# A change to a kernel

A Trainium2 kernel in Tile. Each change is traced through the code before it is run; then its result is given, and at the end why.

## The inputs

From the reference program:

~~~python
D_MODEL = 1024
BATCH = 1
SEQ = 1024
DEPTH = 1
HEAD_DIM = 64
N_Q_HEADS = 8
N_KV_HEADS = 2
WINDOW = 128
ATT_BLOCK = 128
N_BUCKETS = 32
MAX_DISTANCE = 128
REC_HEADS = 4
REC_KEY_DIM = 128
REC_VAL_DIM = 128
REC_CHUNK = 64
D_FF = 2816
PLE_DIM = 256
EPS = 1e-6
ATT_Q_W = N_Q_HEADS * HEAD_DIM
ATT_KV_W = N_KV_HEADS * HEAD_DIM
REC_K_W = REC_HEADS * REC_KEY_DIM
REC_V_W = REC_HEADS * REC_VAL_DIM
IN_W = ATT_Q_W + 2 * ATT_KV_W + 2 * REC_K_W + 2 * REC_V_W + 2 * D_MODEL
kernel_name = "hybrid_swa_hgrn2_macaron_block"
_drawn_inputs = setup_inputs
def setup_inputs(seed: int = 0) -> dict:
    key = jax.random.key(seed)
    ks = jax.random.split(key, 24)
    f32 = jnp.float32
    def nrm(k, shape, scale):
        return jax.random.normal(k, shape, f32) * scale
    def gain(k, shape):
        return 1.0 + 0.05 * jax.random.normal(k, shape, f32)
    return {
        "x": nrm(ks[0], (BATCH, SEQ, D_MODEL), 1.0),
        "p": nrm(ks[1], (DEPTH, BATCH, SEQ, PLE_DIM), 1.0),
        "rel_bias": nrm(ks[2], (N_BUCKETS, N_Q_HEADS), 0.5),
        "lb_param": nrm(ks[3], (DEPTH + 1, REC_K_W), 1.0),
        "norm_ffn1": gain(ks[4], (DEPTH, D_MODEL)),
        "w_ffn1_in": nrm(ks[5], (DEPTH, D_MODEL, 2 * D_FF), D_MODEL ** -0.5),
        "w_ffn1_out": nrm(ks[6], (DEPTH, D_FF, D_MODEL), D_FF ** -0.5),
        "norm_mix": gain(ks[7], (DEPTH, D_MODEL)),
        "w_in": nrm(ks[8], (DEPTH, D_MODEL, IN_W), D_MODEL ** -0.5),
        "attn_sinks": nrm(ks[9], (DEPTH, N_Q_HEADS), 1.0),
        "rec_norm": gain(ks[10], (DEPTH, REC_VAL_DIM)),
        "w_att_proj": nrm(ks[11], (DEPTH, ATT_Q_W, D_MODEL), ATT_Q_W ** -0.5),
        "w_rec_proj": nrm(ks[12], (DEPTH, REC_V_W, D_MODEL), REC_V_W ** -0.5),
        "w_out": nrm(ks[13], (DEPTH, D_MODEL, D_MODEL), D_MODEL ** -0.5),
        "norm_ffn2": gain(ks[14], (DEPTH, D_MODEL)),
        "w_ffn2_in": nrm(ks[15], (DEPTH, D_MODEL, 2 * D_FF), D_MODEL ** -0.5),
        "w_ffn2_out": nrm(ks[16], (DEPTH, D_FF, D_MODEL), D_FF ** -0.5),
        "norm_ple": gain(ks[17], (DEPTH, D_MODEL)),
        "w_ple_gate": nrm(ks[18], (DEPTH, D_MODEL, D_MODEL), D_MODEL ** -0.5),
        "w_ple_proj": nrm(ks[19], (DEPTH, PLE_DIM, D_MODEL), PLE_DIM ** -0.5),
        "norm_final": gain(ks[20], (D_MODEL,)),
    }
def setup_inputs(seed=0):
    import zlib
    import numpy as np
    out = dict(_drawn_inputs(seed))
    spreads = {}
    factors = {'norm_ffn1': 2.678,
     'attn_sinks': 8.0,
     'rec_norm': 3.9,
     'norm_ffn2': 3.284,
     'norm_ple': 54.312,
     'rel_bias': 3.733}
    for name, (base, spread) in spreads.items():
        noise = np.random.default_rng([zlib.crc32(name.encode()), seed]).standard_normal(out[name].shape)
        drawn = base * np.exp(spread * noise) if base else spread * noise
        out[name] = __import__('jax').numpy.asarray(drawn.astype(out[name].dtype))
    for name, factor in factors.items():
        out[name] = (out[name] * factor).astype(out[name].dtype)
    return out
~~~

## The kernel

This version passes the check below. Parts that the changes do not touch are left out, as marked.

~~~python
from contextlib import ExitStack
import concourse.bass as bass
import concourse.tile as tile
from concourse import bass_utils, mybir
from concourse._compat import with_exitstack
F32 = mybir.dt.float32
F32R = mybir.dt.float32r
I32 = mybir.dt.int32
AF = mybir.ActivationFunctionType
ALU = mybir.AluOpType
AX = mybir.AxisListType
P = 128
T = 1024
HB = 512
D = 1024
DC = D // P
DFF = 2816
FC = DFF // P
PLE = 256
EPS = 1e-6
NEG = -1e30
ATT_SCALE = 64 ** -0.5
C_AQ, C_AK, C_AV, C_RQ, C_RF, C_RI, C_RG, C_GA, C_GB = 0, 512, 640, 768, 1280, 1792, 2304, 2816, 3840
NB = T // P
HALVES = (slice(0, HB), slice(HB, T))
R_FFN1, R_MIX, R_FFN2, R_PLE, R_FINAL, R_LB0, R_LB1, R_REC = 0, 8, 16, 24, 32, 40, 44, 48
N_ROWS = 49
class InOrder:
    def __init__(self, tc, engine):
        self.tc, self.engine = tc, engine
    def __getattr__(self, name):
        method = getattr(self.engine, name)
        def call(*args, **kwargs):
            return self.tc.keep_in_program_order(method(*args, **kwargs))
        return call
class Engines:
    def __init__(self, tc):
        self.tensor, self.sync, self.gpsimd = tc.nc.tensor, tc.nc.sync, tc.nc.gpsimd
        self.scalar, self.vector = InOrder(tc, tc.nc.scalar), InOrder(tc, tc.nc.vector)
@with_exitstack
def kernel_body(ctx: ExitStack, tc: tile.TileContext, x, p, rel_bias, lb_param, norm_ffn1, w_ffn1_in,
                      w_ffn1_out, norm_mix, w_in, attn_sinks, rec_norm, w_att_proj, w_rec_proj, w_out,
                      norm_ffn2, w_ffn2_in, w_ffn2_out, norm_ple, w_ple_gate, w_ple_proj, norm_final,
                      c_ident, c_onehot, c_negrow, c_levels, out):
    nc = Engines(tc)
    const = ctx.enter_context(tc.tile_pool(name="const", bufs=1))
    blk_pool = ctx.enter_context(tc.tile_pool(name="blk", bufs=38))
    stage = ctx.enter_context(tc.tile_pool(name="stage", bufs=3))
    wpool = ctx.enter_context(tc.tile_pool(name="wpool", bufs=7))
    scr_pool = ctx.enter_context(tc.tile_pool(name="scr", bufs=5))
    small = ctx.enter_context(tc.tile_pool(name="small", bufs=3))
    psum = ctx.enter_context(tc.tile_pool(name="psum", bufs=8, space=bass.MemoryType.PSUM))
    dram = ctx.enter_context(tc.tile_pool(name="dram", bufs=1, space=bass.MemoryType.DRAM))
    def blk(dt=F32, name="blk"):
        return blk_pool.tile([P, T], dt, name=name, tag="blk")
    def scr(name="scr"):
        return scr_pool.tile([P, HB], F32, name=name, tag="scr")
    def bank():
        return psum.tile([P, HB], F32, name="ps", tag="ps")
    def f32(t):
        return t.bitcast(F32)
    ident = const.tile([P, P], F32, name="ident")
    nc.sync.dma_start(ident, c_ident)
    levels = const.tile([P, 320], I32, name="levels")
    warm = const.tile([P, 1], F32, name="warm")
    nc.vector.memset(warm, 0.0)
    nc.scalar.activation(warm, warm, AF.Silu)
    def split(src, dt_hi, dt_lo, hi_eng=None, lo_eng=None):
        (hi_eng or nc.scalar.copy)(dt_hi, src)
        (lo_eng or nc.vector).tensor_sub(dt_lo, src, f32(dt_hi))
    GROUPS = (6, 6, 5, 5)
    PAIRED = (0, 4, 1, 5, 2, 6, 3, 7)
    PLAIN = 2
    def cols(w, c, n=P, k0=0, kc=DC):
        return w[k0 * P:(k0 + kc) * P, c:c + n].rearrange("(k p) c -> p k c", p=P)
    def load_cols(*a, **kw):
        return lambda raw: nc.sync.dma_start(raw.rearrange("p (k c) -> p k c", c=P), cols(*a, **kw))
    def load_aq(i):
        def load(raw):
            rv = raw.rearrange("p (k j c) -> p k j c", j=2, c=64)
            for j in range(2):
                nc.sync.dma_start(rv[:, :, j, :], cols(w_in[0], C_AQ + (4 * j + i) * 64, 64))
        return load
    def load_att_proj(c):
        def load(raw):
            for j in range(2):
                nc.sync.dma_start(
                    raw[64 * j:64 * j + 64, :].rearrange("p (k c) -> p k c", c=P),
                    w_att_proj[0, 256 * j:256 * j + 256, c * P:(c + 1) * P].rearrange("(k p) c -> p k c", p=64))
        return load
    def plan_ffn(n, w_up, w_down):
        f0 = 0
        for f in range(FC):
            yield f"gate{n}.{f}", DC, load_cols(w_up, f * P)
            yield f"up{n}.{f}", DC, load_cols(w_up, DFF + f * P)
        for gn in GROUPS:
            for c in range(DC):
                yield f"down{n}.{f0}.{c}", gn, load_cols(w_down, c * P, P, f0, gn)
            f0 += gn
    HEAD = (("ri", C_RI), ("rf", C_RF), ("rq", C_RQ), ("rg", C_RG))
    GATES = [f"g{n}{c}" for c in range(DC) for n in "ab"]
    MIX = ["av", "ak", "aq0", "aq1", *GATES[0:3], "aq2", *GATES[3:6], "aq3"]
    MIX += [f"{n}{hh}" for hh in range(4) for n, _ in HEAD] + GATES[6:]
    def plan_mix():
        c0 = {f"{n}{hh}": c + hh * P for hh in range(4) for n, c in HEAD}
        c0.update({f"g{n}{c}": (C_GA, C_GB)["ab".index(n)] + c * P for c in range(DC) for n in "ab"})
        c0.update({"av": C_AV, "ak": C_AK})
        for key in MIX:
            yield key, DC, load_aq(int(key[2])) if key[:2] == "aq" else load_cols(w_in[0], c0[key])
        for c in range(DC):
            yield f"pa{c}", 4, load_att_proj(c)
            yield f"pb{c}", 4, load_cols(w_rec_proj[0], c * P, P, 0, 4)
        for c in PAIRED:
            yield f"out{c}", DC, load_cols(w_out[0], c * P)
    def plan_ple():
        for r in range(2):
            for c in range(DC):
                yield f"ple{r}.{c}", DC, load_cols(w_ple_gate[0], c * P)
    plan = [*plan_ffn(1, w_ffn1_in[0], w_ffn1_out[0]), *plan_mix(), *plan_ffn(2, w_ffn2_in[0], w_ffn2_out[0]),
            *plan_ple()]
    raws, items, where = [], [], {}
    def plain(key):
        return int(key.split(".")[1]) < PLAIN
    for r, (key, _, _) in enumerate(plan):
        if key[:2] != "up" or plain(key):
            where[key] = len(items)
            items.append((r, key[:4] == "gate" and not plain(key)))
    prepared = [{} for _ in items]
    done = [0, 0]
    def load_to(r):
        while len(raws) < min(r, len(plan)):
            i = len(raws)
            raw = stage.tile([P, plan[i][1] * P], F32, name="wraw", tag="wraw")
            plan[i][2](raw)
            raws.append(raw)
    def parts(src, n, lo_eng=None):
        hi = wpool.tile([P, n], F32R, name="whi", tag="w")
        lo = wpool.tile([P, n], F32R, name="wlo", tag="w")
        split(src, hi, lo, lo_eng=lo_eng)
        return [(hi[:, i:i + HB], lo[:, i:i + HB]) for i in range(0, n, HB)] if n == T else (hi, lo)
    def columns_step(i, r):
        load_to(r + 3)
        n = plan[r][1] * P
        hi = wpool.tile([P, n], F32R, name="whi", tag="w")
        lo = wpool.tile([P, n], F32R, name="wlo", tag="w")
        split(raws[r], hi, lo, lo_eng=nc.gpsimd if plan[r][0][:3] == "ple" else None)
        raws[r] = None
        prepared[i]["w"] = hi, lo
    def halves_step(i, r, step):
        w = prepared[i]
        if step == 1:
            load_to(r + 3)
# ... lines 153 to 159 left out
        elif step == 3:
            s = blk(name="wsum")
            nc.vector.tensor_sub(s[:, 0:HB], raws[r][:, 0:HB], raws[r + 1][:, 0:HB])
            nc.vector.tensor_sub(s[:, HB:T], raws[r][:, HB:T], w.pop("s")[:, HB:T])
            w["S3"], w["S4"] = parts(s, T)
            raws[r] = None
            load_to(r + 4)
        else:
            t = wpool.tile([P, T], F32R, name="whl", tag="w")
            split(raws[r + 1][:, HB:T], t[:, 0:HB], t[:, HB:T])
            w["A22"] = t[:, 0:HB], t[:, HB:T]
            raws[r + 1] = None
            load_to(r + 5)
    def ensure(i, step=1):
        while done < [min(i, len(items) - 1), step] and done[0] < len(items):
            k, n = done
            r, halves = items[k]
            if n == (4 if halves else 1):
                if k == len(items) - 1:
                    return
                done[:] = [k + 1, 0]
                continue
            if halves:
                halves_step(k, r, n + 1)
            else:
                columns_step(k, r)
            done[1] = n + 1
    deferred = []
    def flush():
        while deferred:
            deferred.pop(0)()
    def weights(key):
        i = where[key]
        ensure(i)
        ensure(i + 1)
        flush()
        return prepared[i].pop("w")
    def passes(w, k, xs):
        wh = w[0][:, k * P:(k + 1) * P]
        wl = w[1][:, k * P:(k + 1) * P]
        return (wh, xs[k][0]), (wh, xs[k][1]), (wl, xs[k][0])
    side = []
    def side_step():
        if side:
            side[0][0] -= 1
            if side[0][0] == 0:
                side.pop(0)[1]()
    def gemm_steps(w, kc, xs, ps):
        for k in range(kc):
            for n, (wk, xk) in enumerate(passes(w, k, xs)):
                for b in range(2):
                    nc.tensor.matmul(ps[b], wk, xk[:, HALVES[b]], start=(k == 0 and n == 0),
                                     stop=(k == kc - 1 and n == 2))
            side_step()
            yield
    def product7(key, right, post, before={}):
        i = where[key]
        w = prepared[i]
        def step(n):
            for f in before.get(n, ()):
                f()
        def prod(ps, left, rt, first=True):
            wh, wl = w.pop(left)
            for k in range(4):
                xh, xl = right[k][rt]
                ks = slice(k * P, (k + 1) * P)
                for n, (a, b) in enumerate(((wh, xh), (wh, xl), (wl, xh))):
                    nc.tensor.matmul(ps, a[:, ks], b, start=first and k + n == 0, stop=k == 3 and n == 2,
                                     skip_group_check=not first)
                side_step()
        ensure(i, 2)
        step(1)
        a = bank()
        prod(a, "A11", "B11")
        flush()
        ensure(i, 3)
        step(2)
        b = bank()
# ... lines 238 to 244 left out
        nc.vector.tensor_add(u2, b, p1)
        ensure(i, 4)
        step(4)
        prod(a, "A12", "B21", first=False)
        u4 = scr("u4")
        nc.vector.tensor_add(u4, e, u2)
        ensure(i + 1, 1)
        step(5)
        g = bank()
# ... lines 254 to 258 left out
        post.c22(g, u4)
        ensure(i + 1, 2)
        step(7)
        prod(g, "A22", "T4", first=False)
        post.c12(f, u4)
        deferred.append(lambda: post.c21(g, u2))
    class Halves:
        def __init__(self):
            self.x, self.t = {}, {}
        def put(self, k, hi, lo):
            if k:
                h, l = blk(F32R, "xh"), blk(F32R, "xl")
                ts = [(h[:, sl], l[:, sl]) for sl in HALVES]
            else:
                ts = [(t[:, HALVES[0]], t[:, HALVES[1]]) for t in (blk(F32R, "xhl"), blk(F32R, "xhl2"))]
            for b, sl in enumerate(HALVES):
                hi(sl, ts[b][0])
            for b, sl in enumerate(HALVES):
                lo(sl, ts[b][1], f32(ts[b][0]))
                self.t[f"B{k + 1}{b + 1}"] = ts[b]
        def put_x(self, k):
            x = self.x[k]
            self.put(k, lambda sl, hi: nc.scalar.copy(hi, x[:, sl]),
                     lambda sl, lo, hi: nc.vector.tensor_sub(lo, x[:, sl], hi))
        def parts(self, src, a, b):
            hi, lo = blk(F32R, "xh"), blk(F32R, "xl")
            split(src, hi, lo)
            self.t[a], self.t[b] = [(hi[:, sl], lo[:, sl]) for sl in HALVES]
        def sums(self):
            be, bo = self.x.pop(0), self.x.pop(1)
            self.t13, self.t24 = t13, t24 = blk(name="xsum"), blk(name="xsum")
            nc.vector.tensor_sub(t13[:, 0:HB], be[:, HB:T], be[:, 0:HB])
            nc.vector.tensor_sub(t13[:, HB:T], bo[:, HB:T], be[:, HB:T])
            nc.vector.tensor_add(t24[:, 0:HB], t13[:, HB:T], be[:, 0:HB])
            nc.vector.tensor_sub(t24[:, HB:T], bo[:, 0:HB], t24[:, 0:HB])
        def p24(self):
            self.parts(self.t24, "T2", "T4")
            del self.t24
        def p13(self):
            self.parts(self.t13, "T1", "T3")
            del self.t13
        def all(self):
            self.sums()
            self.p24()
            self.p13()
        def __getitem__(self, n):
            return self.t[n]
    def product8(n, f, xt, order, before={}):
        def step(i):
            for a in before.get(i, ()):
                a()
        if f == 0:
            ensure(where[f"up{n}.{f}"])
        ws_ = [weights(f"gate{n}.{f}"), None]
        pg, pu = [bank(), bank()], [bank(), bank()]
        for i, c in enumerate(order):
            step(i)
            xs = [xt[c % 4][f"B{c // 4 + 1}{b + 1}"] for b in range(2)]
            for j, ps in enumerate((pg, pu)):
                if ws_[j] is None:
                    ws_[j] = weights(f"up{n}.{f}")
                wh, wl = (w[:, c * P:(c + 1) * P] for w in ws_[j])
                for m, (w, part) in enumerate(((wh, 0), (wh, 1), (wl, 0))):
                    for b in range(2):
                        nc.tensor.matmul(ps[b], w, xs[b][part], start=i == 0 and m == 0, stop=i == DC - 1 and m == 2)
                side_step()
        step(DC)
        return pg, pu
    def gemm(key, kc, xs):
        w = weights(key)
        ps = [bank(), bank()]
        for _ in gemm_steps(w, kc, xs, ps):
            pass
        return ps
    def sums(acc, nt=NB):
        v = small.tile([P, nt], F32, name="st_v", tag="st_v")
        for t0 in range(0, nt, 4):
            n = min(4, nt - t0)
            ps = bank()
            for t in range(n):
                nc.tensor.transpose(ps[:, t * P:(t + 1) * P], acc[:, (t0 + t) * P:(t0 + t + 1) * P], ident)
            nc.vector.tensor_reduce(v[:, t0:t0 + n], ps[:, 0:n * P].rearrange("p (t q) -> p t q", q=P), AX.X,
                                    ALU.add)
        return v
    def rsqrt_steps(v, n_feat, nt=NB):
        nc.vector.tensor_scalar(v, v, 1.0 / n_feat, EPS, ALU.mult, ALU.add)
        bits = small.tile([P, nt], I32, name="st_b", tag="st_b")
        nc.vector.tensor_scalar(bits, v.bitcast(I32), -0.5, 1597463007.0, ALU.mult, ALU.add)
        r = bits.bitcast(F32)
        nc.vector.tensor_scalar_mul(v, v, -0.5)
        for _ in range(3):
            yield
            r2 = small.tile([P, nt], F32, name="st_r2", tag="st_r2")
            nc.vector.tensor_mul(r2, r, r)
            nc.vector.tensor_mul(r2, r2, v)
            rn = small.tile([P, nt], F32, name="st_r", tag="st_r")
            nc.vector.scalar_tensor_tensor(rn, r2, 1.5, r, ALU.add, ALU.mult)
            r = rn
        return r
    def rsqrt(v, n_feat, nt=NB):
        steps = rsqrt_steps(v, n_feat, nt)
        while True:
            try:
                next(steps)
            except StopIteration as e:
                return e.value
    def stats(acc, n_feat, nt=NB):
        return rsqrt(sums(acc, nt), n_feat, nt)
    def bcast(r, name):
        rb = blk(name=name)
        for b in range(2):
            ps = bank()
            for t in range(4):
                nc.tensor.transpose(ps[:, t * P:(t + 1) * P], r[:, 4 * b + t:4 * b + t + 1].to_broadcast([P, P]),
                                    ident)
            nc.scalar.copy(rb[:, HALVES[b]], ps)
        return rb
    R = {}
    def stats_later(acc, first_at=5, then=3):
        def first():
            R["r"] = stats(acc, D)
        def second():
            R["rstd"] = bcast(R["r"], "rstd")
        R.pop("rstd", None)
        side.extend([[first_at, first], [then, second]])
    def add_square(acc, h, c):
        if c == 0:
            nc.scalar.activation(acc, h, AF.Square)
        else:
            for b, sl in enumerate(HALVES):
                sq = scr("sq")
                nc.scalar.activation(sq, h[:, sl], AF.Square)
                (nc.vector if b and c == DC - 1 else nc.gpsimd).tensor_add(acc[:, sl], acc[:, sl], sq)
    def prep(h, gcol, name):
        hi = blk(F32R, name + "h")
        lo = blk(F32R, name + "l")
        for sl in HALVES:
            nc.scalar.activation(hi[:, sl], h[:, sl], AF.Copy, scale=gcol)
        for sl in HALVES:
            nc.vector.scalar_tensor_tensor(lo[:, sl], h[:, sl], gcol, f32(hi)[:, sl], ALU.mult, ALU.subtract)
        return hi, lo
    rows = const.tile([64, P], F32, name="rows")
    nc.sync.dma_start(rows[R_FFN1:R_FFN1 + DC, :], norm_ffn1.rearrange("o (c q) -> (o c) q", q=P))
    xcol = {}
    for i, c in enumerate(PAIRED):
        xcol[c] = blk(name="xcol")
        nc.sync.dma_start(xcol[c].rearrange("p (t q) -> p t q", q=P),
                          x[0, :, c * P:(c + 1) * P].rearrange("(t p) q -> p t q", p=P))
        if i == 1:
            load_to(2)
    for r0, src in ((R_MIX, norm_mix), (R_FFN2, norm_ffn2), (R_PLE, norm_ple)):
        nc.sync.dma_start(rows[r0:r0 + DC, :], src.rearrange("o (c q) -> (o c) q", q=P))
    nc.sync.dma_start(rows[R_FINAL:R_FINAL + DC, :], norm_final.rearrange("(c q) -> c q", q=P))
    nc.sync.dma_start(rows[R_LB0:R_LB0 + 8, :], lb_param.rearrange("l (c q) -> (l c) q", q=P))
    nc.sync.dma_start(rows[R_REC:R_REC + 1, :], rec_norm)
    nc.sync.dma_start(levels, c_levels)
    rel_t = const.tile([32, 8], F32, name="rel_t")
    nc.sync.dma_start(rel_t, rel_bias)
    onehot = blk(name="onehot")
    nc.sync.dma_start(onehot[0:32, 0:384], c_onehot)
    nc.sync.dma_start(onehot[0:8, 384:768], c_negrow)
    sinks = const.tile([P, 8], F32, name="sinks")
    nc.sync.dma_start(sinks, attn_sinks.to_broadcast([P, 8]))
    pcol = const.tile([P, N_ROWS], F32, name="pcol")
    def gain(r, c):
        return pcol[:, r + c:r + c + 1]
    ps = bank()
    nc.tensor.transpose(ps[:, 0:DC], rows[0:DC, :], ident[0:DC, 0:DC])
    nc.vector.tensor_copy(pcol[:, 0:DC], ps[:, 0:DC])
    hspill = dram.tile([DC, P, T], F32, name="hspill")
    aspill = dram.tile([2, FC, P, T], F32, name="aspill")
    xv = const.tile([P, NB], F32, name="xv")
    xt = [Halves() for _ in range(4)]
    def take_x(c):
        h = blk(name="hT")
        pair, k = xt[c % 4], c // 4
        ps = [bank(), bank()]
        src = xcol.pop(c)
        for b in range(2):
            for t in range(4):
                nc.tensor.transpose(ps[b][:, t * P:(t + 1) * P], src[:, (4 * b + t) * P:(4 * b + t + 1) * P], ident)
        g = gain(R_FFN1, c)
        pair.put(k, lambda sl, hi: nc.scalar.activation(hi, ps[sl.start // HB], AF.Copy, scale=g),
                 lambda sl, lo, hi: nc.vector.scalar_tensor_tensor(lo, ps[sl.start // HB], g, hi, ALU.mult,
                                                                   ALU.subtract))
        for b, sl in enumerate(HALVES):
            nc.scalar.copy(h[:, sl], ps[b])
        pair.x[k] = blk(name="xe")
        nc.vector.tensor_scalar_mul(pair.x[k], h, g)
        nc.sync.dma_start(hspill[c], h)
    xrow = {}
    def load_rows(ts):
        for t in ts:
            xrow[t] = blk(name="xrow")
            nc.sync.dma_start(xrow[t], x[0, t * P:(t + 1) * P, :])
    def squares(ts):
        for t in ts:
            r = xrow.pop(t)
            nc.scalar.activation(r, r, AF.Square, accum_out=xv[:, t:t + 1])
    def first_rstd():
        R["rstd"] = bcast(rsqrt(xv, D), "rstd")
    def first_units(xt):
        us = [Gated(1, f) for f in range(2)]
        take_x(0)
        take_x(4)
        before = {i: [lambda c=PAIRED[i + 1]: take_x(c)] for i in range(1, 7)}
        before[4].append(xt[0].sums)
        before[5].append(xt[0].p24)
        before[6].append(xt[0].p13)
        us[0].keep(*product8(1, 0, xt, PAIRED, before))
        us[1].keep(*product8(1, 1, xt, PAIRED, {
            0: [xt[1].sums, xt[1].p24], 1: [xt[1].p13], 2: [xt[2].sums, xt[2].p24], 4: [xt[2].p13],
            5: [xt[3].sums, xt[3].p24], 7: [lambda: ensure(where["gate1.2"], 2)]}))
        return {
            2: {1: [lambda: load_rows((0, 1))], 2: [xt[3].p13, lambda: load_rows((2, 3)), lambda: squares((0, 1))],
                3: [lambda: load_rows((4, 5)), lambda: squares((2, 3))],
                4: [lambda: load_rows((6, 7)), lambda: squares((4, 5))], 5: [lambda: squares((6, 7)), first_rstd]},
            3: {4: [us[0].rest], 6: [us[1].rest]}}
    def small_params():
        ps = bank()
        nc.tensor.transpose(ps[:, 0:N_ROWS], rows[0:N_ROWS, :], ident[0:N_ROWS, 0:N_ROWS])
        nc.vector.tensor_copy(pcol[:, DC:], ps[:, DC:N_ROWS])
    lb = const.tile([P, 4], F32, name="lb")
    lb1 = const.tile([P, 4], F32, name="lb1")
    reld = dram.tile([8, P * 384], F32, name="reld")
    def parameters():
        small_params()
        ps = bank()
        nc.tensor.matmul(ps[0:8, 0:384], rel_t, onehot[0:32, 0:384], start=True, stop=True)
        relrow = small.tile([8, 384], F32, name="relrow", bufs=1)
        nc.vector.tensor_add(relrow, ps[0:8, 0:384], onehot[0:8, 384:768])
        nc.sync.dma_start(reld.rearrange("h (r k) -> h r k", k=384),
                            relrow.rearrange("h (o k) -> h o k", o=1).to_broadcast([8, P, 384]))
        lbm = small.tile([P, 4], F32, name="lbm", bufs=1)
        nc.vector.tensor_max(lbm, pcol[:, R_LB0:R_LB0 + 4], pcol[:, R_LB1:R_LB1 + 4])
        lbe = small.tile([P, 2, 4], F32, name="lbe", bufs=1)
        for j, r in enumerate((R_LB0, R_LB1)):
            nc.vector.tensor_sub(lbe[:, j, :], pcol[:, r:r + 4], lbm)
        nc.scalar.activation(lbe, lbe, AF.Exp)
        lbs = small.tile([P, 4], F32, name="lbs", bufs=1)
        nc.vector.tensor_add(lbs, lbe[:, 0, :], lbe[:, 1, :])
        nc.vector.reciprocal(lbs, lbs)
        nc.vector.tensor_mul(lb, lbe[:, 0, :], lbs)
        nc.vector.tensor_scalar(lb1, lb, -1.0, 1.0, ALU.mult, ALU.add)
    side.append([40, parameters])
    class Gated:
        def __init__(self, n, f):
            self.n, self.f = n, f
            self.g, self.u = blk(name="a"), blk(name="u")
        def silu(self, sl):
            nc.scalar.activation(self.g[:, sl], self.g[:, sl], AF.Silu)
        def keep(self, pg, pu):
            for b, sl in enumerate(HALVES):
                nc.scalar.copy(self.g[:, sl], pg[b])
            for b, sl in enumerate(HALVES):
                nc.scalar.copy(self.u[:, sl], pu[b])
        def rest(self):
            nc.vector.tensor_mul(self.g, self.g, R["rstd"])
            nc.scalar.activation(self.g, self.g, AF.Silu)
            self.out()
        def all(self, pg, pu):
            for b, sl in enumerate(HALVES):
                nc.vector.tensor_mul(self.g[:, sl], pg[b], R["rstd"][:, sl])
                self.silu(sl)
            for b, sl in enumerate(HALVES):
                nc.vector.tensor_copy(self.u[:, sl], pu[b])
            self.out()
        def out(self):
            nc.gpsimd.tensor_mul(self.u, self.u, R["rstd"])
            nc.gpsimd.tensor_mul(self.g, self.g, self.u)
            nc.sync.dma_start(aspill[self.n - 1, self.f], self.g)
        def c11(self, a):
            sl = HALVES[0]
            nc.vector.tensor_mul(self.g[:, sl], a, R["rstd"][:, sl])
            self.silu(sl)
        def c22(self, g, u4):
            nc.vector.tensor_add(self.u[:, HALVES[1]], g, u4)
        def c12(self, f, u4):
            sl = HALVES[1]
            nc.vector.tensor_add(self.g[:, sl], f, u4)
            nc.vector.tensor_mul(self.g[:, sl], self.g[:, sl], R["rstd"][:, sl])
            self.silu(sl)
        def c21(self, g, u2):
            nc.vector.tensor_add(self.u[:, HALVES[0]], g, u2)
            self.out()
    def swiglu(n, xt, next_row, after, first):
        araw, gs = {}, {}
        def fetch(f):
            araw[f] = blk(name="araw")
            nc.sync.dma_start(araw[f], aspill[n - 1, f])
        def part(f):
            gs[f] = split_blk(araw.pop(f), "g")
        last = {3: [lambda: fetch(0), lambda: fetch(1)], 6: [lambda: part(0), lambda: fetch(2), lambda: fetch(3)],
                7: [lambda: part(1), lambda: fetch(4)]}
        before = {**first(xt), FC - 1: last}
        for f in range(PLAIN, FC):
            product7(f"gate{n}.{f}", xt, Gated(n, f), before.get(f, {}))
        hT = []
        nxt = []
# ... lines 558 to 561 left out
        for c in range(DC):
            h = blk(name="hT")
            nc.sync.dma_start(h, hspill[c])
            hT.append(h)
        f0 = 0
        for gi, gn in enumerate(GROUPS):
            final = gi == len(GROUPS) - 1
            def down(c, ps, final=final):
                for b, sl in enumerate(HALVES):
                    nc.vector.scalar_tensor_tensor(hT[c][:, sl], ps[b], 0.5, hT[c][:, sl], ALU.mult, ALU.add)
                if final:
                    nxt.append(prep(hT[c], gain(next_row, c), "xg"))
                    add_square(acc, hT[c], c)
                    after(c, hT[c])
# ... lines 576 to 578 left out
            for c in range(DC):
                if not final and c == 0:
                    fetch(f1)
                ps = gemm(f"down{n}.{f0}.{c}", gn, [gs[f] for f in range(f0, f1)])
                deferred.append(lambda c=c, ps=ps, down=down: down(c, ps))
                if not final and c < GROUPS[gi + 1]:
                    if c + 1 < GROUPS[gi + 1]:
                        fetch(f1 + c + 1)
# ... lines 587 to 591 left out
    def split_blk(src, name):
        hi, lo = blk(F32R, name + "h"), blk(F32R, name + "l")
        for sl in HALVES:
            split(src[:, sl], hi[:, sl], lo[:, sl])
        return hi, lo
    def spill(c, h):
        nc.sync.dma_start(hspill[c], h)
    _, xg, acc = swiglu(1, xt, R_MIX, spill, first_units)
    stats_later(acc)
    tasks = {}
    queue = []
    def proj_task(key):
        w = weights(key)
        ps = [bank(), bank()]
        yield from gemm_steps(w, DC, xg, ps)
        deferred.append(lambda: projected(key, ps))
    def projected(key, ps):
        if key in GATES:
            j, c = "ab".index(key[1]), int(key[2:])
            for b, sl in enumerate(HALVES):
                o = scr("gl")
                nc.vector.tensor_mul(o, ps[b], R["rstd"][:, sl])
                nc.sync.dma_start(gspill[j, c, :, sl], o)
        elif key[:2] in ("aq", "ak"):
            o = [[blk(F32R, key) for _ in range(1 if key[1] == "q" else 2)] for _ in range(2)]
            for b, sl in enumerate(HALVES):
                t = scr("qk")
                nc.vector.tensor_mul(t, ps[b], R["rstd"][:, sl])
                for j in range(2):
                    (stack_q if key[1] == "q" else stack_k)(t, o[j], j, sl)
            tasks[key] = o
        else:
            o = blk(name=key)
            for b, sl in enumerate(HALVES):
                nc.vector.tensor_mul(o[:, sl], ps[b], R["rstd"][:, sl])
            tasks[key] = o
    def rows_of(j):
        return slice(64 * j, 64 * j + 64), slice(64 - 64 * j, 128 - 64 * j)
    def stack_q(t, o, j, sl):
        own, other = rows_of(j)
        nc.scalar.copy(o[0][own, sl], t[own, :])
        nc.vector.tensor_sub(o[0][other, sl], t[own, :], f32(o[0])[own, sl])
    def stack_k(t, o, j, sl):
        own, other = rows_of(j)
        nc.scalar.copy(o[0][own, sl], t[own, :])
        nc.scalar.copy(o[0][other, sl], t[own, :])
        nc.vector.tensor_sub(o[1][own, sl], t[own, :], f32(o[0])[own, sl])
        nc.vector.tensor_sub(o[1][other, sl], t[own, :], f32(o[0])[own, sl])
    def pump(n):
        while n and queue:
            try:
                next(queue[0])
                n -= 1
            except StopIteration:
                queue.pop(0)
    def need(name):
        while name not in tasks:
            if not queue:
                flush()
            pump(1)
        return tasks.pop(name)
    def to_tok(src, name):
        o = blk(name=name)
        for b in range(2):
            ps = bank()
            for t in range(4):
                c = 4 * b + t
                nc.tensor.transpose(ps[:, t * P:(t + 1) * P], src[:, c * P:(c + 1) * P], ident)
            nc.scalar.copy(o[:, HALVES[b]], ps)
        return o
    gspill = dram.tile([2, DC, P, T], F32, name="gspill")
    queue += [proj_task(key) for key in MIX]
    bias = [blk(name="bias") for _ in range(2)]
    for j in range(2):
        src = bass.AP(reld.tensor, reld.offset + j * 4 * P * 384 + 127, [[383, P], [P * 384, 4], [1, 256]])
        nc.sync.dma_start(bias[j].rearrange("p (h k) -> p h k", k=256), src)
    avT = need("av")
# ... lines 669 to 672 left out
    def attention(i, u, q, dst):
# ... lines 674 to 676 left out
        for j in range(2):
# ... lines 678 to 693 left out
            else:
                nc.vector.scalar_tensor_tensor(
                    sv[:, j], pv, ATT_SCALE, bj.rearrange("p (o k) -> p o k", o=1).to_broadcast([P, 2, 256]),
                    ALU.mult, ALU.add)
        sink = sinks[:, i:i + 5:4].rearrange("p (j o) -> p j o", o=1).to_broadcast([P, 2, 2])
        m4 = small.tile([P, 2, 2], F32, name="m4", tag="m4")
        nc.vector.tensor_reduce(m4, sv, AX.X, ALU.max)
        nc.vector.tensor_max(m4, m4, sink)
        d4 = small.tile([P, 2, 2], F32, name="d4", tag="d4")
        nc.vector.tensor_sub(d4, sink, m4)
        nm4 = small.tile([P, 2, 2], F32, name="nm4", tag="nm4")
        nc.vector.tensor_scalar_mul(nm4, m4, -1.0)
        den = small.tile([P, 2, 2], F32, name="den", tag="den")
# ... lines 707 to 713 left out
        nc.vector.tensor_tensor(
            out=s.rearrange("p (a k) -> p a k", k=256), in0=s.rearrange("p (a k) -> p a k", k=256),
            in1=den.rearrange("p j (n o) -> p (j n) o", o=1).to_broadcast([P, 4, 256]), op=ALU.mult)
        yield
        sts = []
        for j in range(2):
            pt = bank()
            for a in range(4):
                if n0 == 0 and a == 0:
                    continue
                nc.tensor.transpose(pt[:, a * P:(a + 1) * P], s[:, (4 * j + a) * P:(4 * j + a + 1) * P], ident)
            a0 = P if n0 == 0 else 0
            st = scr("pT")
            nc.scalar.copy(st[:, a0:], pt[:, a0:])
            sts.append(st)
        yield
        po = bank()
# ... lines 731 to 743 left out
    for step in range(16 + 2):
        if step < 16:
            i, u = divmod(step, 4)
            if u == 0:
                q = aq.pop(0) if i == 0 else need(f"aq{i}")
                o = blk(name="att")
                outs.append(o)
            units.append(attention(i, u, q, o))
            next(units[step])
            pump(2)
# ... lines 754 to 756 left out
        if step >= 2:
            next(units[step - 2], None)
            pump(2)
    def hgrn(hh):
# ... lines 761 to 773 left out
        at = blk(name="at")
        for b in range(2):
# ... lines 776 to 779 left out
            nc.vector.tensor_tensor(
                out=at[:, HALVES[b]].rearrange("p (c t) -> p c t", t=P), in0=ps.rearrange("p (c t) -> p c t", t=P),
                in1=ident.rearrange("p (o t) -> p o t", o=1).to_broadcast([P, 4, P]), op=ALU.mult)
        def upper(x, b):
            return x.rearrange("p (n x b) -> p n x b", x=2, b=b)[:, :, 1, :]
        def fold(x, b, side, factor):
            n = T // b // 2
            v = x.rearrange("p (n x b) -> p n x b", x=2, b=b)[:, :, side, :]
            w = factor[:, 0:2 * n].rearrange("p (n x) -> p n x", x=2)[:, :, 1 - side:2 - side]
            (nc.gpsimd if side else nc.vector).tensor_tensor(out=v, in0=v, in1=w.to_broadcast([P, n, b]), op=ALU.mult)
        def double(factor, n):
            fn = decays[:, T - 2 * n:T - n]
            v = factor[:, 0:2 * n].rearrange("p (n x) -> p n x", x=2)
            nc.vector.tensor_tensor(out=fn.rearrange("p (n x) -> p n x", x=1), in0=v[:, :, 0:1],
                                    in1=v[:, :, 1:2], op=ALU.mult)
            return fn
        def folds(*bs):
            for b in bs:
                fold(k, b, 0, F[b])
        def place(ps_, level, sub, j, c0, nc_, b):
            rows_ = slice(64 * j, 64 * j + 64) if sub else slice(0, P)
            width = 64 if sub else P
            dst = at[rows_, c0 * P:(c0 + nc_) * P].rearrange("p (c t) -> p c t", t=P)
            dst = dst[:, :, width * j:width * j + width].rearrange("p c (n x b) -> p c n x b", x=2, b=b)[:, :, :, 1, :]
            n = width // b // 2
            m0, m1 = level
            nc.vector.copy_predicated(
                dst, levels[rows_, m0:m1].rearrange("p (o n b) -> p o n b", o=1, b=b)
                .to_broadcast([64 if sub else P, nc_, n, b]),
                ps_.rearrange("p c (n b) -> p c n b", b=b))
        decays = blk(name="decays")
# ... lines 811 to 813 left out
        F = {1: f}
# ... lines 815 to 824 left out
        def two_levels(b):
            tiles = [blk(name="q48") for _ in range(2)]
            F[2 * b] = double(F[b], T // b // 2)
            def part(i, g):
                return tiles[i][:, 0:768].rearrange("p (s g u) -> p s g u", g=3, u=32)[:, :, g, :]
# ... lines 830 to 834 left out
            for i, sl in enumerate(HALVES):
                u = upper(q[:, sl], 2 * b).rearrange("p (s n) b -> p s n b", s=8)
                nc.scalar.copy(part(i, 1).rearrange("p s (n b) -> p s n b", b=2 * b), u)
                nc.gpsimd.tensor_tensor(
                    out=part(i, 2).rearrange("p s (n b) -> p s n b", b=2 * b), in0=u,
                    in1=near[:, 8 * i:8 * i + 8].to_broadcast([P, 8, 16 // b, 2 * b]), op=ALU.mult)
            fold(q, 2 * b, 1, F[2 * b])
            F[4 * b] = double(F[2 * b], T // b // 4)
# ... lines 843 to 845 left out
        for b in range(2):
            ps = bank()
            for t in range(4):
                c = 4 * b + t
                nc.tensor.matmul(ps[:, t * P:(t + 1) * P], k[:, c * P:(c + 1) * P], q12[:, c * P:(c + 1) * P],
                                 start=True, stop=True)
            pvs.append(ps.rearrange("p (c g u) -> p c g u", g=2, u=64))
        folds(2)
        for b, pv in enumerate(pvs):
# ... lines 855 to 857 left out
        def weigh(b, tiles, m0):
            pvs = []
            for i in range(2):
                ps = bank()
                for t in range(4):
                    for j in range(2):
                        c0 = (4 * i + t) * P + 64 * j
                        nc.tensor.matmul(ps[64 * j:64 * j + 64, t * P:t * P + 96], k[:, c0:c0 + 64],
                                         tiles[i][:, (2 * t + j) * 96:(2 * t + j + 1) * 96], start=True, stop=True)
                pvs.append(ps.rearrange("p (c u) -> p c u", u=P))
            folds(b, 2 * b)
            for i, pv in enumerate(pvs):
# ... lines 870 to 891 left out
        S = blk(name="S")
# ... lines 893 to 919 left out
        yield
        rr = bcast(r, "rrstd")
        nc.gpsimd.tensor_mul(rg, rg, rr)
        nc.vector.scalar_tensor_tensor(o, o, gain(R_REC, 0), rg, ALU.mult, ALU.mult)
        recs.append(o)
    recs = []
    for hh in range(4):
# ... lines 927 to 932 left out
    def load_gates(c):
        g = [blk(name="gate") for _ in range(2)]
        for j in range(2):
            nc.sync.dma_start(g[j], gspill[j, c])
        return g
    flush()
    ms = []
    gts = [load_gates(0), load_gates(1)]
    def merge(pa, pb, g):
# ... lines 942 to 951 left out
        for b, sl in enumerate(HALVES):
            nc.vector.tensor_sub(ml[:, sl], ga[:, sl], f32(mh)[:, sl])
        ms.append((mh, ml))
    for c in range(DC):
        if c + 2 < DC:
            gts.append(load_gates(c + 2))
        pa = gemm(f"pa{c}", 4, atts)
        pb = gemm(f"pb{c}", 4, recs)
        deferred.append(lambda a=(pa, pb, gts[c]): merge(*a))
    acc = blk(name="accm")
    xt = [Halves() for _ in range(4)]
    def residual(c, h, ps):
        for b, sl in enumerate(HALVES):
            nc.vector.tensor_add(h[:, sl], ps[b], h[:, sl])
        pair, k = xt[c % 4], c // 4
        e = pair.x[k] = blk(name="xe")
        nc.scalar.activation(e, h, AF.Copy, scale=gain(R_FFN2, c))
        add_square(acc, h, PAIRED.index(c))
        nc.sync.dma_start(hspill[c], h)
        if c != 6:
            pair.put_x(k)
    for c in PAIRED:
        h = blk(name="hT")
        nc.sync.dma_start(h, hspill[c])
        ps = gemm(f"out{c}", DC, ms)
        deferred.append(lambda a=(c, h, ps): residual(*a))
    flush()
    side.extend([[1, lambda: R.update(r=stats(acc, D))], [4, lambda: R.update(rstd=bcast(R["r"], "rstd"))]])
    def second_units(xt):
        order = (0, 4, 1, 5, 2, 3, 7, 6)
        us = [Gated(2, f) for f in range(2)]
        ps = product8(2, 0, xt, order, {
            0: [lambda: xt[2].put_x(1)], 2: [xt[0].sums, xt[0].p24], 4: [xt[0].p13], 5: [xt[1].sums], 7: [xt[1].p24]})
        us[0].all(*ps)
        ps = product8(2, 1, xt, order, {
            0: [xt[1].p13], 1: [xt[2].sums, xt[2].p24], 2: [xt[2].p13], 3: [xt[3].sums, xt[3].p24],
            5: [xt[3].p13], 7: [lambda: ensure(where["gate2.2"], 2)]})
        us[1].all(*ps)
        return {}
    hT, xg, acc = swiglu(2, xt, R_PLE, lambda c, h: None, second_units)
    stats_later(acc, 9, 6)
    stats_later(acc, 9, 6)
# ... lines 994 to 1001 left out
    def embed():
        for k in range(2):
            wps.append(split_blk(wpraw[k], "wp"))
        for j in range(2):
            ph, pl = blk(F32R, "ph"), blk(F32R, "pl")
            for b, sl in enumerate(HALVES):
                ps = bank()
                for t in range(4):
                    nc.tensor.transpose(ps[:, t * P:(t + 1) * P],
                                        prow[j][:, (4 * b + t) * P:(4 * b + t + 1) * P], ident)
                split(ps, ph[:, sl], pl[:, sl])
            pt.append((ph, pl))
    def product(w, kc, xs, sl):
        ps = bank()[:, 0:sl.stop - sl.start]
        for k in range(kc):
            for n, (wk, xk) in enumerate(passes(w, k, xs)):
                nc.tensor.matmul(ps, wk, xk[:, sl], start=(k == 0 and n == 0), stop=(k == kc - 1 and n == 2))
            side_step()
        return ps
    def turn(c, t0, n, hg):
        ps = bank()
        for t in range(n):
            nc.tensor.transpose(ps[:, t * P:(t + 1) * P], hg[:, t * P:(t + 1) * P], ident)
        for t in range(n):
            (nc.scalar.copy if t % 2 else nc.vector.tensor_copy)(
                orow[t0 + t][c // 4][:, c % 4 * P:(c % 4 + 1) * P], ps[:, t * P:(t + 1) * P])
    def final(t0, n, acc):
        v = sums(acc, n)
        yield
        r = yield from rsqrt_steps(v, D, n)
        for t in range(n):
            yield
            o = orow.pop(t0 + t)
            nc.scalar.activation(o[0], o[0], AF.Copy, scale=r[:, t:t + 1])
            nc.vector.tensor_scalar_mul(o[1], o[1], r[:, t:t + 1])
            for b, sl in enumerate(HALVES):
                nc.sync.dma_start(out[0, (t0 + t) * P:(t0 + t + 1) * P, sl], o[b])
    class Unit:
        def __init__(self, c, t0, n, acc, key, fetch):
            self.c, self.t0, self.n, self.acc, self.key, self.fetch = c, t0, n, acc, key, fetch
            self.sl, self.width = slice(t0 * P, (t0 + n) * P), n * P
        def gate(self):
            if self.key not in ws:
                ws[self.key] = weights(self.key)
            self.pg = product(ws[self.key], DC, xg, self.sl)
        def proj(self):
            c = self.c
            self.pp = bank()[:, 0:self.width]
            for k in range(2):
                for i, (j, m) in enumerate(((0, 0), (0, 1), (1, 0))):
                    nc.tensor.matmul(self.pp, wps[k][j][:, c * P:(c + 1) * P], pt[k][m][:, self.sl],
                                     start=(k + i == 0), stop=(k + i == 3))
        def add(self, meanwhile=lambda: None):
            c, acc = self.c, self.acc
            h = hT[c][:, self.sl]
            g = scr("g")[:, 0:self.width]
            nc.vector.tensor_mul(g, self.pg, R["rstd"][:, self.sl])
            nc.scalar.activation(g, g, AF.Sigmoid)
            meanwhile()
# ... lines 1061 to 1075 left out
        def end(self):
            if self.c == 0:
                for t in range(self.n):
                    if self.t0:
                        orow[self.t0 + t] = [hT[2 * (self.t0 - 4 + t) + b][:, 0:HB] for b in range(2)]
                    else:
                        o = blk(name="orow")
                        orow[t] = [o[:, sl] for sl in HALVES]
            turn(self.c, self.t0, self.n, self.hg)
            if self.c == DC - 1:
                finals.append(final(self.t0, self.n, self.acc))
    ws = {}
    us = []
# ... lines 1089 to 1097 left out
    def finish(wait=False):
        for f in finals:
            for _ in f:
                if not wait:
                    break
# ... lines 1103 to 1124 left out
_INS = ['x', 'p', 'rel_bias', 'lb_param', 'norm_ffn1', 'w_ffn1_in', 'w_ffn1_out', 'norm_mix', 'w_in',
# ... lines 1126 to 1135 left out
    onehot = ((np.arange(32)[:, None] == bucket[None, :]) & valid[None, :]).astype(np.float32)
# ... lines 1137 to 1139 left out
    def mask(width, b, low):
        u = np.arange(width).reshape(-1, 2, b)[:, 1, :].reshape(-1)[None, :]
        lev.append(((s % width) // (2 * b) == u // (2 * b)) & low)
# ... lines 1143 to 1150 left out
def kernel(**inputs):
# ... lines 1152 to 1158 left out
    for name, a in [(n, inputs[n]) for n in _INS] + _constants():
        a = _np.ascontiguousarray(a)
        arrays[f"in_{name}_dram"] = a
        args.append(nc.dram_tensor(f"in_{name}_dram", a.shape, _mybir.dt.from_np(a.dtype),
                                   kind="ExternalInput").ap())
    args.append(nc.dram_tensor("out_0_dram", (1, T, D), F32, kind="ExternalOutput").ap())
# ... lines 1165 to 1169 left out
~~~

## The check

Each version is built for the chip and then run in the instruction-level simulator with its race detector on. The run must end, and the outputs must be finite and agree with the reference within bounds. A version can fail by a data race, a semaphore race, a deadlock, NaN or inf, wrong values, a read of memory that it has not written, or a refusal by the build. The simulator fills memory that was never written with NaN and refuses most reads of bytes that still belong to an earlier tile. Tile gives a tile its slot at its first write; tiles of one tag take their slots in the order in which the code first writes them, while other ready work may be reordered; a deadlock over slots is found when the kernel is built. The race detector takes semaphore waits and drains, with what follows from them, as order. Queue order serves between TensorE's matmuls and transposes, except in the row-tile case below; on another engine it does not order a compute instruction's write after an earlier compute instruction's read, whatever the distance. It also counts as data races, when nothing orders them, two engines on one PSUM bank and 32-partition quadrant, reads included; two matmuls from different row tiles of one tiling mode into one bank and quadrant; and two Pool instructions in which different Q7 cores both read or both write the same 16 partitions, the cores being counted from each operand's start partition. A wait on an engine's compute instruction covers its earlier compute instructions. Most reads of SBUF or PSUM bytes last written under another tensor's name are refused, padding included.

## Change 1, to the kernel above

~~~diff
--- before.py
+++ after.py
@@ -307,21 +307,23 @@
         def step(i):
             for a in before.get(i, ()):
                 a()
-        if f == 0:
-            ensure(where[f"up{n}.{f}"])
-        ws_ = [weights(f"gate{n}.{f}"), None]
+        i = where[f"gate{n}.{f}"]
+        ensure(i)
+        ensure(i + 1)
+        flush()
+        ws_ = [prepared[i + j].pop("w") for j in range(2)]
         pg, pu = [bank(), bank()], [bank(), bank()]
         for i, c in enumerate(order):
             step(i)
             xs = [xt[c % 4][f"B{c // 4 + 1}{b + 1}"] for b in range(2)]
             for j, ps in enumerate((pg, pu)):
-                if ws_[j] is None:
-                    ws_[j] = weights(f"up{n}.{f}")
                 wh, wl = (w[:, c * P:(c + 1) * P] for w in ws_[j])
                 for m, (w, part) in enumerate(((wh, 0), (wh, 1), (wl, 0))):
                     for b in range(2):
                         nc.tensor.matmul(ps[b], w, xs[b][part], start=i == 0 and m == 0, stop=i == DC - 1 and m == 2)
                 side_step()
+            if f < PLAIN - 1 and i >= DC - 2:
+                ensure(where[f"gate{n}.{f}"] + i - DC + 4)
         step(DC)
         return pg, pu
     def gemm(key, kc, xs):
@@ -411,12 +413,8 @@
     nc.sync.dma_start(rows[R_FINAL:R_FINAL + DC, :], norm_final.rearrange("(c q) -> c q", q=P))
     nc.sync.dma_start(rows[R_LB0:R_LB0 + 8, :], lb_param.rearrange("l (c q) -> (l c) q", q=P))
     nc.sync.dma_start(rows[R_REC:R_REC + 1, :], rec_norm)
-    nc.sync.dma_start(levels, c_levels)
     rel_t = const.tile([32, 8], F32, name="rel_t")
     nc.sync.dma_start(rel_t, rel_bias)
-    onehot = blk(name="onehot")
-    nc.sync.dma_start(onehot[0:32, 0:384], c_onehot)
-    nc.sync.dma_start(onehot[0:8, 384:768], c_negrow)
     sinks = const.tile([P, 8], F32, name="sinks")
     nc.sync.dma_start(sinks, attn_sinks.to_broadcast([P, 8]))
     pcol = const.tile([P, N_ROWS], F32, name="pcol")
@@ -455,8 +453,10 @@
         for t in ts:
             r = xrow.pop(t)
             nc.scalar.activation(r, r, AF.Square, accum_out=xv[:, t:t + 1])
+    def first_r():
+        R["r"] = rsqrt(xv, D)
     def first_rstd():
-        R["rstd"] = bcast(rsqrt(xv, D), "rstd")
+        R["rstd"] = bcast(R["r"], "rstd")
     def first_units(xt):
         us = [Gated(1, f) for f in range(2)]
         take_x(0)
@@ -467,12 +467,12 @@
         before[6].append(xt[0].p13)
         us[0].keep(*product8(1, 0, xt, PAIRED, before))
         us[1].keep(*product8(1, 1, xt, PAIRED, {
-            0: [xt[1].sums, xt[1].p24], 1: [xt[1].p13], 2: [xt[2].sums, xt[2].p24], 4: [xt[2].p13],
-            5: [xt[3].sums, xt[3].p24], 7: [lambda: ensure(where["gate1.2"], 2)]}))
+            0: [xt[1].sums, xt[1].p24], 1: [xt[1].p13], 2: [xt[2].sums, xt[2].p24, lambda: load_rows((0, 1))],
+            4: [xt[2].p13, lambda: squares((0, 1)), lambda: load_rows((2, 3))], 5: [xt[3].sums, xt[3].p24],
+            6: [lambda: squares((2, 3)), lambda: load_rows((4, 5))], 7: [lambda: ensure(where["gate1.2"], 2)]}))
         return {
-            2: {1: [lambda: load_rows((0, 1))], 2: [xt[3].p13, lambda: load_rows((2, 3)), lambda: squares((0, 1))],
-                3: [lambda: load_rows((4, 5)), lambda: squares((2, 3))],
-                4: [lambda: load_rows((6, 7)), lambda: squares((4, 5))], 5: [lambda: squares((6, 7)), first_rstd]},
+            2: {1: [lambda: squares((4, 5)), lambda: load_rows((6, 7)), xt[3].p13],
+                3: [lambda: squares((6, 7)), first_r], 5: [first_rstd]},
             3: {4: [us[0].rest], 6: [us[1].rest]}}
     def small_params():
         ps = bank()
@@ -481,14 +481,22 @@
     lb = const.tile([P, 4], F32, name="lb")
     lb1 = const.tile([P, 4], F32, name="lb1")
     reld = dram.tile([8, P * 384], F32, name="reld")
+    rel1 = dram.tile([8, 384], F32, name="rel1")
+    onehots = []
+    def load_onehot():
+        nc.sync.dma_start(levels, c_levels)
+        onehot = blk(name="onehot")
+        nc.sync.dma_start(onehot[0:32, 0:384], c_onehot)
+        nc.sync.dma_start(onehot[0:8, 384:768], c_negrow)
+        onehots.append(onehot)
     def parameters():
         small_params()
         ps = bank()
+        onehot = onehots.pop()
         nc.tensor.matmul(ps[0:8, 0:384], rel_t, onehot[0:32, 0:384], start=True, stop=True)
         relrow = small.tile([8, 384], F32, name="relrow", bufs=1)
         nc.vector.tensor_add(relrow, ps[0:8, 0:384], onehot[0:8, 384:768])
-        nc.sync.dma_start(reld.rearrange("h (r k) -> h r k", k=384),
-                            relrow.rearrange("h (o k) -> h o k", o=1).to_broadcast([8, P, 384]))
+        nc.sync.dma_start(rel1, relrow)
         lbm = small.tile([P, 4], F32, name="lbm", bufs=1)
         nc.vector.tensor_max(lbm, pcol[:, R_LB0:R_LB0 + 4], pcol[:, R_LB1:R_LB1 + 4])
         lbe = small.tile([P, 2, 4], F32, name="lbe", bufs=1)
@@ -500,7 +508,11 @@
         nc.vector.reciprocal(lbs, lbs)
         nc.vector.tensor_mul(lb, lbe[:, 0, :], lbs)
         nc.vector.tensor_scalar(lb1, lb, -1.0, 1.0, ALU.mult, ALU.add)
-    side.append([40, parameters])
+    def spread():
+        for h in range(8):
+            nc.sync.dma_start(reld[h:h + 1, :].rearrange("h (r k) -> (h r) k", k=384),
+                              rel1[h:h + 1, :].to_broadcast([P, 384]))
+    side.extend([[200, load_onehot], [28, parameters], [28, spread]])
     class Gated:
         def __init__(self, n, f):
             self.n, self.f = n, f
~~~

### Trace

1. Hunks in order.
- `product8`: the weights of gate and up are both ensured and popped at the start. In f=0 the next unit's two weights are ensured at i=6 and i=7. Touches tags "w" and "wraw".
- The loads of `levels` and `onehot` leave the start of the program.
- `first_rstd` is split into `first_r` and `first_rstd` through `R["r"]`.
- `first_units`: row loads and squares move into unit 1 and `xt[3].p13` moves to step 1 of unit 2. Touches tag "blk", 38 slots.
- New `rel1` in DRAM, `onehots`, `load_onehot`. `parameters` now writes `rel1`.
- `spread` makes eight DRAM-to-DRAM DMAs into `reld`. The side list becomes 200, 28, 28.

2. Do the indices in `product8` hit the right items? The items are gate.0 = g, up.0 = g+1, gate.1 = g+2, up.1 = g+3, gate.2 = g+4. The comprehension runs before the loop rebinds `i`. In f=0, `where[...] + i - DC + 4` gives g+2 at i=6 and g+3 at i=7. In f=1, `f < PLAIN - 1` is false, so nothing is added. The f=1 call then finds both items done and pops "w". After the loop, `step(DC)` does not use `i`.

3. Does "w" (7 slots) hold? Gate.0 and up.0 take 4, and gate.1 takes 2 at i=6, making 6. At i=7 up.1's hi takes the seventh. Its lo needs gate.0's slot, and `ensure` stands after the j loop, so gate.0's last matmul is already traced. That matmul needs x chunk 7, whose `take_x(7)` was traced at step 6. No wait points forward.

4. Before the change, `weights(up.1)` also ran halves step 1 of gate.2. Is that lost? `ensure(where["gate1.2"], 2)` at step 7 starts from done=[g+3, 1], goes on to gate.2 and runs its steps 1 and 2. Live beside them are gate.1 and up.1, four tiles, the same set that stood there before. `second_units` has the same line for gate2.2. The inside of steps 1 and 2 is partly left out.

5. Does "wraw" (3 slots) hold? up.1 is r=3, so `load_to(6)` brings raws up to 5. Step 1 at r=4 does `load_to(r + 3)`, raws up to 6, and raw 6 takes raw 3's slot. Raw 3 was released by up.1's split, traced at i=7 of f=0. Closed.

6. Does "blk" overflow in unit 1, now that rows come earlier? At its start: 16 B tiles, 6 xe (pairs 1 to 3), 4 T tiles and 2 of us[0] make 28.
- Step 0: sums, 30; then 28; p24, 30; then 29.
- Step 1: p13, 31; then 30.
- Step 2: sums 32, p24 32, then 31; rows 0 and 1, 33.
- Step 4: p13 35, then 34; squares, 32; rows 2 and 3, 34.
- Step 5: 36, then 35.
- Step 6: 33, then 35 with rows 4 and 5.
- Step 7: one weight-sum tile, 36; `keep` of us[1], 38.

Unit 2, step 1 then gives 36, 38 with rows 6 and 7, and `p13` asks for a 39th and 40th. The suspicion is a slot deadlock.

7. Step 6 keeps all B tiles alive, which needs correction. For k=0 `put` stores B11 and B12 in separate tiles, `blk(F32R, "xhl"), blk(F32R, "xhl2")`. The printed `prod` calls name B11, B21 and T4, and the others are partly left out. The usual seven-product form needs B22 and T1 to T4 but never B12. Counting B12 as live would also put the passing code over: 35, plus onehot, plus rows 0 and 1 is 38, and the wsum makes 39, while onehot's release stands later in Vector order. So B12 dies after its last matmul in unit 1: pair 0 after i=0, pair 1 after i=2, pair 2 after i=4, pair 3 after i=6.

8. Recount: after step 2, 32, then 31. Step 4 peaks at 33 and leaves 31. Step 5 peaks at 33 and leaves 32. Step 6 leaves 31. Step 7 makes 32, and `keep` 34. Unit 2 step 1: 32, 34, then 36 at p13 and 35 after it. Its wsum gives 36. Squares of 6 and 7 take two away before rstd, g and u arrive. All are below 38.

9. Are the before keys all called? Unit 2 uses 1, 3 and 5. `step(1)` and `step(5)` are printed; key 3 stood in the old dictionary with squares that `xv` needed. All eight `xv` columns are written in keys 4 and 6 of unit 1 and 1 and 3 of unit 2, before `rsqrt(xv, D)`. `R["r"]` is an "st_r" tile of 3 slots, and no other st_r is made before `first_rstd` at step 5. `c11`, which reads rstd, has the same place relative to step 5 as before.

10. When do the side entries fire? `product8` makes 16 steps, so 32 for two units; `product7` makes 28. 32 + 6·28 = 200, the end of unit 7. `parameters` is at 228, the end of unit 8, and `spread` at 256, the end of unit 9. All precede the first reads of `gain(R_MIX, c)`, `lb`, `levels` and `reld`. The first `stats_later` extends an empty list.

11. Does onehot fit at unit 7's end? 28 x tiles, rstd, g and u, and up to two weight sums make 33, and 34 with onehot. PSUM inside `parameters`: f and g live, perhaps one or two more, plus two new banks; at most 8.

12. Who writes what onehot's readers read? Both regions, `[0:32, 0:384]` and `[0:8, 384:768]`, are loaded under that tile before `onehots.pop()`. `pcol[:, DC:]` is written before its readers, and `rows` is loaded at the start.

13. `spread`: the destination `reld[h:h+1, :]` viewed as [128, 384] has h stride 49152 = 128·384, mergeable. The source is [1, 384] broadcast; a source may repeat, by the Trainium skill's page on DMA. No dtype changes, so the sync queue is legal. Contents equal the former broadcast.

14. Is rel1 read after it lands? Two DMAs on one queue are not ordered, says the same page; the order must be a semaphore wait. `rel1` is a pool tile like `hspill`, so the write-read pair gets its wait. The bias read through `reld.tensor` overlaps heads 0-3 or 4-7, four of the writes each, tracked as the single write was.

15. Forecast: no fault follows from the printed lines. The riskiest new access is the bias read behind eight separate `reld` writes, closed by `reld` being a tracked tile and `spread` traced at step 256. The tightest new pressure is `p13` with rows 6 and 7 at 36 of 38, closed by the separate B12 tiles. Left-out halves steps keep a little doubt.

Verdict before the run: it passes the check (chance of passing: 86 in 100).

### Result

The version passed the check. It also gave the right result on a Trainium2 chip.

## Why change 1 passed

A near version deadlocked:

~~~text
DeadlockException: Deadlock detected!
Tile whi_630 (needed by I-632, InstTensorCopy from kernel.py::34) is waiting for a slot of tag 'w' of pool 'wpool' (bufs=7); all of that tag's slots are held by whi_593, whi_600, whi_619, whl_625, wlo_594, wlo_601, wlo_620.
Tile wraw_818 (needed by I-819, InstDMACopy from kernel.py::77) is waiting for a slot of tag 'wraw' (without tag= or offset=, a tile's tag is its name) of pool 'stage' (bufs=3); all of that tag's slots are held by wraw_591, wraw_623, wraw_628.
If the tiles on a line above must be live at the same time, raise bufs= for their tag or give some of them another tag.
  line 1177, in kernel: with _tile.TileContext(nc) as tc:
~~~

From that version to this one:

~~~diff
--- before.py
+++ after.py
@@ -323,5 +323,5 @@
                         nc.tensor.matmul(ps[b], w, xs[b][part], start=i == 0 and m == 0, stop=i == DC - 1 and m == 2)
                 side_step()
-            if i >= DC - 2:
+            if f < PLAIN - 1 and i >= DC - 2:
                 ensure(where[f"gate{n}.{f}"] + i - DC + 4)
         step(DC)
~~~

The easiest place to break is tag "w", with seven slots. In f=1, `f < PLAIN - 1` is false for f=1, so gate1.2 gets only steps 1 and 2 from `ensure(where["gate1.2"], 2)`. Its later steps wait for `product7`, which asks for them between products that pop earlier weights.

The near version lacks that guard. At i=6 it ensures gate.2, step 1. At i=7 it ensures the next item, gate.3, which forces gate.2's steps 3 and 4 and gate.3's step 1 before any of gate.2's products is issued.

The message fits. Likely whi_593/wlo_594 are step 1, whi_600/wlo_601 step 2, whi_619/wlo_620 step 3 and whl_625 step 4: 2+2+2+1 = 7, all gate.2's. Between 601 and 619 there is room for the 12 matmuls of i=7. whi_630 is then gate.3's first tile. Its copy, I-632, sits in the Scalar order kept by `InOrder`. Later Scalar work, such as `keep` and the split of `xt[3].p13`, stands behind it, and the message shows none of the seven freed, likely because gate.2's products need that work before any of these tiles has had its last read. wraw_818 is likely a consequence.

The rule comes from the message and the stated slot behaviour. In f=0 the lookahead is only gate.1 and up.1, and gate.0's last matmuls are already traced and need nothing later.

The trace in hindsight. Step 2 reads the guard correctly and steps 3 and 4 follow the "w" tiles, but none asks what the guard prevents. Step 4 never adds gate.2's four tiles to the four live: eight demanded of seven, safe because the i=7 matmuls need no later Scalar or Vector work.

Step 6's "38, and `p13` asks for a 39th and 40th" is false and corrected in steps 7 and 8: 34, then 36. Step 15's "tightest new pressure is `p13`" is false: in f=0 "w" fills all seven slots and up.1's lo must wait for gate.0's.

The B12 lifetimes and seven-product order rest on left-out lines of `product7`; step 14 rests on builder tracking. The pass settles that the slots suffice and that no race was found around `rel1` and `reld`; the chip run gave right values.

To carry over. When a change prepares weights further ahead, list every tile of the tag that all forced steps leave live, and check that their releasing reads need nothing queued in program order behind the waiting write.
